# A change to a kernel

A Trainium2 kernel in Tile. Each change is traced through the code before it is run; then its result is given, and at the end why.

## The inputs

From the reference program:

~~~python
D_MODEL = 1024
BATCH = 1
SEQ = 256
DEPTH = 1
CHUNK = 64
N_META = 16
Q_BLOCK = 128
SB_HEADS = 8
SB_HEAD_DIM = 64
SB_WIDTH = SB_HEADS * SB_HEAD_DIM
MLA_HEADS = 8
MLA_Q_LORA = 384
MLA_KV_LORA = 256
MLA_NOPE = 64
MLA_ROPE = 32
MLA_V = 64
MLA_WIDTH = MLA_HEADS * MLA_V
ROPE_THETA = 10000.0
N_BRANCH = 2
IN_COLS = 3 * SB_WIDTH + MLA_Q_LORA + MLA_KV_LORA + MLA_ROPE + N_BRANCH * D_MODEL
D_FF = 2816
EPS = 1e-6
NEG_INF = -1e30
PAD_CHUNK_ID = 2 ** 30
N_HEADS = 8
HEAD_DIM = 64
ATTN_WIDTH = N_HEADS * HEAD_DIM
CONV_WIDTH = D_MODEL // 2
CONV_KERNEL = 31
N_EXPERTS = 32
TOP_K = 4
D_EXPERT = D_MODEL
SWIGLU_LIMIT = 7.0
SWIGLU_ALPHA = 1.702
MOE_BLOCK = 128
RMS_EPS = 1e-5
LN_EPS = 1e-5
N_MOD = 6
COL_SIZES = (CONV_WIDTH, CONV_WIDTH,
             ATTN_WIDTH, ATTN_WIDTH, ATTN_WIDTH,
             N_HEADS,
             D_MODEL, D_MODEL)
IN_COLS_2 = sum(COL_SIZES)
_drawn_inputs = setup_inputs
def setup_inputs(seed=0):
    out = dict(first_inputs(seed))
    for name, value in second_inputs(seed + 1).items():
        if name != "x":
            out[name + "_2"] = value
    return out
def setup_inputs(seed=0):
    import zlib
    import numpy as np
    out = dict(_drawn_inputs(seed))
    spreads = {}
    factors = {'ffn1_pre_g': 3.162,
     'ffn1_post_g': 4.167,
     'mix_pre_g': 2.759,
     'b_gate': 7.509,
     'q_norm_g': 8.0,
     'kv_norm_g': 8.0,
     'mix_post_g': 3.677,
     'ffn2_pre_g': 5.335,
     'ffn2_post_g': 7.506,
     'b_ada_2': 3.853,
     'norm1_g_2': 8.0,
     'conv_b_2': 55.12,
     'conv_ln_g_2': 38.978,
     'conv_ln_b_2': 64.0,
     'norm2_g_2': 3.195,
     'b_router_2': 29.313,
     'b_exp_in_2': 23.69,
     'b_exp_out_2': 64.0}
    for name, (base, spread) in spreads.items():
        noise = np.random.default_rng([zlib.crc32(name.encode()), seed]).standard_normal(out[name].shape)
        drawn = base * np.exp(spread * noise) if base else spread * noise
        out[name] = __import__('jax').numpy.asarray(drawn.astype(out[name].dtype))
    for name, factor in factors.items():
        out[name] = (out[name] * factor).astype(out[name].dtype)
    return out
~~~

## The kernel

This version passes the check below. Parts that the changes do not touch are left out, as marked.

~~~python
from contextlib import ExitStack
from itertools import cycle
import numpy as np
import concourse.bass as bass
import concourse.tile as tile
from concourse import mybir
from concourse._compat import with_exitstack
F32 = mybir.dt.float32
F32R = mybir.dt.float32r
U32 = mybir.dt.uint32
I32 = mybir.dt.int32
AF = mybir.ActivationFunctionType
ALU = mybir.AluOpType
AX = mybir.AxisListType
P = 128
NM = 16
TR = 256
T = TR + NM
D = 1024
DC = D // P
DFF = 2816
FC = DFF // P
NE = 32
FIX = 2
SL = 64
NEG = -1e30
SIG, EXP = "sigmoid_and_others", "natural_log_exp_and_others"
WT = 2048
RAW = 5
RAW2 = 6
FULL = 18
GW, GMAX = 4, 5
XB = 2
YG, YB = 3, 4
ADA0 = 5
AB = 3
_PAR = [
# ... lines 38 to 43 left out
_PCOL = {}
# ... lines 45 to 48 left out
NPAR = _n + 1 + NE
_CONST = [("ident", P), ("tri", P), ("utri", P), ("cmask", P), ("iota", P), ("fold", P), ("iota2", P), ("half", 2)]
_CCOL = {}
# ... lines 52 to 55 left out
NCONST = _n
def _constants():
    c = np.zeros((P, NCONST), np.float32)
    i = np.arange(P)
    def put(name, v):
        c[:, _CCOL[name]: _CCOL[name] + v.shape[1]] = v
# ... lines 62 to 65 left out
    put("iota", np.tile((i % SL)[None, :], (P, 1)))
    put("fold", (i[:, None] % SL == i[None, :] % SL).astype(np.float32))
    put("half", (i[:, None] // NM == np.array([1, 0])[None, :]).astype(np.float32))
    put("iota2", np.tile(i[None, :], (P, 1)))
    return c
def _rope_tables():
    pos = np.concatenate([np.arange(NM, T), np.arange(NM)]).astype(np.float32)
    inv = (np.float32(10000.0) ** (-np.arange(16, dtype=np.float32) / np.float32(16))).astype(np.float32)
    ang = (pos[None, :] * inv[:, None]).astype(np.float32)
    cos, sin = np.cos(ang), np.sin(ang)
    return np.concatenate([np.tile(cos, (8, 1)), np.tile(np.concatenate([-sin, sin]), (4, 1))], axis=1).astype(np.float32)
def _tiles(f):
    def cut(w, k0, k1, c0, c1):
        return w[k0 * P:k1 * P, c0:c1].reshape(k1 - k0, P, c1 - c0).transpose(1, 0, 2)
    ada = ((cut(f["w_ada_2"][0], 4 * h, 4 * h + 4, 512 * g, 512 * g + 512)) for g in range(12) for h in range(2))
    def ffn(n):
        wg, wu, wd = (f[f"{n}_w_{x}"][0] for x in ("gate", "up", "down"))
        for g in range(FC // 2):
            yield cut(wg, 0, 8, 256 * g, 256 * g + 256)
            yield cut(wu, 0, 8, 256 * g, 256 * g + 256)
            if g >= ADA0:
                yield next(ada)
        for g in range(4):
            for k0, k1 in ((0, 8), (8, 16), (16, 22)):
                yield cut(wd, k0, k1, 256 * g, 256 * g + 256)
                if k0 == 0 and g <= ADA0 or k0 == 8 and g < ADA0 - 3:
                    yield next(ada)
# ... lines 93 to 132 left out
_DENSE = {
# ... lines 134 to 139 left out
_SHAPES = [t.shape[1:] for t in _tiles({n: np.broadcast_to(np.float32(0), (1,) + s) for n, s in _DENSE.items()})]
class K:
    def __init__(self, ctx, tc, a):
        nc = self.nc = tc.nc
        self.tc, self.a = tc, a
        self.cp = ctx.enter_context(tc.tile_pool(name="const", bufs=1, reuse_waits="tile"))
        self.wp = ctx.enter_context(tc.tile_pool(name="w", bufs=1, reuse_waits="tile"))
        self.pp = ctx.enter_context(tc.tile_pool(name="ps", bufs=1, space=bass.MemoryType.PSUM))
        cp = self.cp
        self.n_tile = 0
        self.places = cycle([self.raw])
        self.dense = ctx.enter_context(ExitStack())
        self.sp = self.dense.enter_context(tc.tile_pool(name="split", bufs=1, reuse_waits="tile"))
        self.background = []
        self.tables, self.specials = None, []
        self.xT = cp.tile([P, DC, T], F32, name="xT")
        self.par = cp.tile([P, NPAR], F32, name="par")
        self.con = cp.tile([P, NCONST], F32, name="con")
        def load_x(c, d):
            nc.sync.dma_start(out=self.xT[:, c:d], in_=a["xT"][:, c:d])
        nc.sync.dma_start(out=self.par[:, :DC], in_=a["par"][:, :DC])
        load_x(0, 2)
        self.ahead = [self.next_raw(2)]
        load_x(2, 5)
        self.ahead.append(self.next_raw())
        load_x(5, 8)
        nc.sync.dma_start(out=self.par[:, DC:], in_=a["par"][:, DC:])
        nc.sync.dma_start(out=self.con, in_=a["con"])
        def filled(name, v, n=1, dt=F32):
            t = cp.tile([P, n], dt, name=name)
            nc.vector.memset(t if dt == F32 else t.bitcast(F32), v)
            return t
        self.ones = filled("ones", 1.0, P)
        self.ones_r = filled("ones_r", 1.0, P, F32R)
        self.eps6 = filled("eps6", 1e-6)
        self.eps5 = filled("eps5", 1e-5)
        self.mod = cp.tile([P, 48], F32, name="mod")
        self.gm = cp.tile([P, 2, DC], F32, name="gm")
        self.ident = self.const("ident")
        f = cp.tile([P, DC * T], F32, name="f")
        self.f = f.rearrange("p (c t) -> p c t", c=DC)
        self.y = f[:, :DC * TR].rearrange("p (c t) -> p c t", c=DC)
    def pcol(self, name, i):
        c = _PCOL[name] + i
        return self.par[:, c:c + 1]
    def const(self, name):
        n = dict(_CONST)[name]
        return self.con[:, _CCOL[name]:_CCOL[name] + n]
    def psum(self):
        return self.pp.tile([P, 512], F32, tag="ps", name="ps", bufs=3)
    def psum2(self):
        return self.pp.tile([P, 512], F32, tag="at", name="at", bufs=5)
    def special(self, name, **kw):
        if self.tables == "loop":
            return self.nc.scalar.activation(**kw)
        dep = mybir.DependencyInfo(mybir.DependencyClass.NoSync, mybir.DependencyReason.DATA)
        if self.tables != name:
            t = self.nc.scalar.preload_act_table_set(name).ins
            for i in self.specials:
                self.tc.add_manual_dep(t, i, dep, reason="tables")
            self.tables, self.specials, self.preload = name, [], t.name
        i = self.nc.scalar.activation(**kw).ins
        self.tc.add_manual_dep(i, self.preload, dep, reason="tables")
        self.specials.append(i.name)
    def load(self, src, kc, n, parts=1, t=None):
        if t is None:
            t = next(self.places)()
        v = t[:, :kc * n].rearrange("p (k n) -> p k n", k=kc)
        q = -(-kc // parts)
        for i in range(0, kc, q):
            self.nc.sync.dma_start(out=v[:, i:i + q], in_=src[:, i:i + q])
        return v
    def raw(self):
        return self.wp.tile([P, WT], F32, tag="raw", name="raw", bufs=RAW)
    def next_raw(self, parts=1, t=None):
        i = self.n_tile
        self.n_tile += 1
        kc, n = _SHAPES[i]
        return self.load(self.a["dense"][i, :, :kc * n].rearrange("p (k n) -> p k n", k=kc), kc, n, parts, t)
    def split(self, v, pool=None):
# ... lines 220 to 223 left out
        for c in (slice(0, q), slice(q, kc)):
# ... lines 225 to 227 left out
            wh, wl = ((pool or self.sp).tile([P, WT // 2], F32R, name=t, tag=f"{t}{c.start}" if pool else t,
# ... lines 229 to 234 left out
    def weight(self):
        w = self.split(self.ahead.pop(0) if self.ahead else self.next_raw())
        for _ in range(self.per_tile):
            if self.background:
                with self.tc.high_priority(offset=-400):
                    self.background.pop(0)()
        return w
    per_tile = 0
    def chain(self, ps, lhs, rhs, kc, first=True, last=True):
        mm = self.nc.tensor.matmul
        for k in range(kc):
            lh, ll = lhs(k)
            rh, rl = rhs(k)
            mm(ps, lhsT=lh, rhs=rh, start=first and k == 0, stop=False)
            mm(ps, lhsT=lh, rhs=rl, start=False, stop=False)
            mm(ps, lhsT=ll, rhs=rh, start=False, stop=last and k == kc - 1)
    @staticmethod
    def cols(w, b):
        s = slice(b * P, b * P + P)
        return lambda k: w(k, s)
    @staticmethod
    def toks(h, l, n):
        return lambda k: (h[:, k, :n], l[:, k, :n])
    def split_act(self, x, h, l):
        return (self.nc.scalar.activation(out=h, in_=x, func=AF.Copy),
                self.nc.vector.tensor_tensor(out=l, in0=x, in1=h.bitcast(F32), op=ALU.subtract))
    def rstd_of(self, pool, r, ps, n, width, eps):
        if r is None:
            r = pool.tile([P, T], F32, tag="rstd", name="rstd", bufs=1)
        self.special(EXP, out=r[:, :n], in_=ps[:, :n], func=AF.Ln, scale=1.0 / width, bias=eps)
        self.special(EXP, out=r[:, :n], in_=r[:, :n], func=AF.Exp, scale=-0.5)
        return r[:, :n]
    def squares(self, pool, chunk, nch, n, tag="sq"):
        ps = self.psum2()
        for c in range(nch):
            sq = pool.tile([P, T], F32, tag=tag, name="sq", bufs=4)
            i = self.nc.scalar.activation(out=sq[:, :n], in_=chunk(c), func=AF.Square)
            if self.tables is None and c == 0:
                self.specials = [i.ins.name]
            self.nc.tensor.matmul(ps[:, :n], lhsT=self.ones, rhs=sq[:, :n], start=(c == 0), stop=(c == nch - 1))
        return ps
    def normed(self, chunk, nch, n, width, eps, gain, uh, ul, shift=None, each=None, ps=None):
        with self.tc.tile_pool(name="norm", bufs=1, reuse_waits="tile") as pool:
            self._normed(pool, chunk, nch, n, width, eps, gain, uh, ul, shift, each, ps)
    def _normed(self, pool, chunk, nch, n, width, eps, gain, uh, ul, shift, each, ps):
# ... lines 280 to 283 left out
        W = 1
        for c in range(0, nch, W):
            m = min(W, nch - c)
            u = pool.tile([P, W, T], F32, tag="u", name="u", bufs=4 if nch > 3 else 2)[:, :m, :n]
# ... lines 288 to 296 left out
            if each is not None:
                for i in range(m):
                    each(c + i, u[:, i])
    def evacuate(self, pool, ps, out, gain, c, nch, sums, half=1.0):
        self.nc.vector.tensor_scalar(out=out, in0=ps, scalar1=gain, scalar2=half, op0=ALU.mult, op1=ALU.mult)
        self.square(pool, ps, c, nch, sums)
    def square(self, pool, x, c, nch, sums, by_token=False):
# ... lines 304 to 306 left out
        mm = lambda sq, **kw: nc.tensor.matmul(total[:, :n], lhsT=self.ones, rhs=sq, **kw)
# ... lines 308 to 310 left out
        sq = pool.tile([P, T], F32, tag="sq1", name="sq1", bufs=2)[:, :n]
# ... lines 312 to 321 left out
    def sums(self, pool):
        return pool.tile([P, T], F32, tag="acc2", name="acc2", bufs=1), self.psum2()
    def opening(self, products, r, n, m, eps, gain, xh, xl, uh, ul, prev=None, shift=None):
        nc, xT = self.nc, self.xT
        with self.tc.tile_pool(name="open", bufs=1, reuse_waits="tile") as pool:
            if prev is not None:
                n0, total = prev
                rp = self.rstd_of(pool, pool.tile([P, T], F32, name="rp"), total, n0, D, self.eps6)
            sums = self.psum2()
            for c in range(DC):
                x = xT[:, c, :n]
                if prev is not None:
                    t = pool.tile([P, T], F32, tag="t", name="t", bufs=3)[:, :n0]
# ... lines 335 to 339 left out
                sq = pool.tile([P, T], F32, tag="sq", name="sq", bufs=3)[:, :n]
# ... lines 341 to 352 left out
            for c in range(DC):
                u = pool.tile([P, T], F32, tag="t", name="u", bufs=3)[:, :n]
# ... lines 355 to 361 left out
def ada_task(k):
    nc, cp = k.nc, k.cp
    sc = cp.tile([P, DC], F32, name="silu_c")
# ... lines 365 to 367 left out
    for g in range(12):
        acc = k.adap.tile([P, 512], F32, tag="acc", name="acc", bufs=1)
# ... lines 370 to 379 left out
        ah = k.adap.tile([P, 512], F32R, tag="acch", name="acch", bufs=1)
        al = k.adap.tile([P, 512], F32R, tag="accl", name="accl", bufs=1)
        k.split_act(acc, ah, al)
        ps = k.psum()
        nc.tensor.matmul(ps, lhsT=k.ones_r, rhs=ah, start=True, stop=False)
        nc.tensor.matmul(ps, lhsT=k.ones_r, rhs=al, start=False, stop=True)
# ... lines 386 to 390 left out
def ffn(k, name, n, ada, prev=None):
    nc, tc = k.nc, k.tc
    with tc.tile_pool(name=name, bufs=1, reuse_waits="tile") as fp:
        k.adap = fp
        uh = fp.tile([P, DC, T], F32R, name="uh")
        ul = fp.tile([P, DC, T], F32R, name="ul")
        hh = fp.tile([P, FC, T], F32R, name="hh")
        hl = fp.tile([P, FC, T], F32R, name="hl")
        r = fp.tile([P, T], F32, name="r")
        rhs = k.toks(uh, ul, n)
        for g in range(FC // 2):
# ... lines 402 to 407 left out
            for b in range(2):
                sg = fp.tile([P, T], F32, tag="sg", name="sg", bufs=3)[:, :n]
                if g == 0:
                    pg, pu = (ps[b][:, :n] for ps in (pgs, pus))
                    x = fp.tile([P, T], F32, tag="sg", name="xg", bufs=3)[:, :n]
# ... lines 413 to 439 left out
def stick_breaking(k, mp, qz, kT, vn, yh, yl):
# ... lines 441 to 445 left out
    def strict(nm, x):
        q, base = {"A": (P - NM, NM - 1), "B": (P, -1), "C": (NM, -1)}[nm]
        d = pair(x)[:, :, 0:q]
        nc.gpsimd.affine_select(out=d, in_=d, pattern=[[0, 2], [1, q]], compare_op=ALU.is_ge,
                                fill=0.0, base=base, channel_multiplier=-1)
    for c in range(4):
        zs, nl, sm = {}, {}, {}
        for i, (nm, r, q0, o) in enumerate(blocks):
# ... lines 454 to 458 left out
            z, e, n = (mp.tile([P, w], F32, tag=x + nm, name=x + nm, bufs=2)[:r] for x in "zen")
# ... lines 460 to 469 left out
        mm = nc.tensor.matmul
# ... lines 471 to 476 left out
        at = {}
        for nm, r, q0, o in blocks:
            nc.vector.tensor_tensor(out=zs[nm], in0=zs[nm], in1=sm[nm], op=ALU.subtract)
            t = mp.tile([P, width[nm]], F32, tag="e" + nm, name="a" + nm, bufs=2)[:r]
# ... lines 481 to 483 left out
        py = psum()
# ... lines 485 to 490 left out
def values(k, uh, ul, w, nk, ncol, vn, col, meta=NM):
    nc = k.nc
    for b, (o, m) in enumerate(((0, P), (P, P), (TR, meta))[:vn.shape[1]]):
        ps = k.psum()
        k.chain(ps[:m, :ncol], lambda j: (uh[:, j, o:o + m], ul[:, j, o:o + m]), lambda j: w(j, slice(0, ncol)), nk)
        nc.scalar.activation(out=vn[:m, b, col:col + ncol], in_=ps[:m, :ncol], func=AF.Copy)
def mixer1(k, prev):
    nc, tc, psum, xT = k.nc, k.tc, k.psum, k.xT
    with ExitStack() as es:
        mp = es.enter_context(tc.tile_pool(name="m1", bufs=1, reuse_waits="tile"))
        uh2 = mp.tile([P, DC, NM + T], F32R, name="muh")
        ul2 = mp.tile([P, DC, NM + T], F32R, name="mul")
        uh, ul = uh2[:, :, NM:], ul2[:, :, NM:]
        r256, r272 = k.toks(uh, ul, TR), k.toks(uh, ul, T)
        yh = mp.tile([P, 4, TR], F32R, name="yh")
        yl = mp.tile([P, 4, TR], F32R, name="yl")
        mh = mp.tile([P, 4, TR], F32R, name="mh")
        ml = mp.tile([P, 4, TR], F32R, name="ml")
        gt = mp.tile([P, 16, TR], F32, name="gt")
        def gates(i):
            for g in range(4 * i, 4 * i + 4):
                w = k.weight()
                for b in range(2):
                    ps = psum()
                    k.chain(ps[:, :TR], k.cols(w, b), r256, DC)
                    nc.vector.tensor_scalar(out=gt[:, 2 * g + b], in0=ps[:, :TR], scalar1=k.pcol("b_gate", 2 * g + b),
                                            scalar2=None, op0=ALU.add)
            sigmoids(k, gt, i)
        with ExitStack() as sb:
            sp = sb.enter_context(tc.tile_pool(name="sb", bufs=1, reuse_waits="tile"))
            qz = sp.tile([P, 4, 2, TR], F32, name="qz")
            nc.gpsimd.memset(qz[64:128, :, 0, :], 0.0)
            nc.gpsimd.memset(qz[0:64, :, 1, :], 0.0)
            r = sp.tile([P, T], F32, name="r")
            ws = [k.weight() for _ in range(2)]
            pss = [p() for p in (k.psum, k.psum2) for _ in range(2)]
            with tc.tile_pool(name="x1", bufs=1, reuse_waits="tile") as xp:
                xh = xp.tile([P, DC, TR], F32R, name="xh")
                xl = xp.tile([P, DC, TR], F32R, name="xl")
                r = k.opening([(ws[i // 2], i % 2, pss[i][:, :TR]) for i in range(4)], r, T, TR, k.eps6,
                              lambda c: k.pcol("mix_pre_g", c), xh, xl, uh, ul, prev)
            sp = sb.enter_context(tc.tile_pool(name="sb1", bufs=1, reuse_waits="tile"))
            kT = sp.tile([P, 4, T], F32, name="kT")
            vn = sp.tile([P, 3, 512], F32, name="vn")
# ... lines 535 to 552 left out
        with tc.tile_pool(name="mla", bufs=1, reuse_waits="tile") as lp:
# ... lines 554 to 557 left out
        op = es.enter_context(tc.tile_pool(name="m1o", bufs=1, reuse_waits="tile"))
# ... lines 559 to 566 left out
def sigmoids(k, gt, i):
    for g in range(2 * i, 2 * i + 2):
        k.special(SIG, out=gt[:, 4 * g:4 * g + 4], in_=gt[:, 4 * g:4 * g + 4], func=AF.Sigmoid)
def branch(k, gt, i, yh, yl, uh=None, ul=None, halves=(0, 1)):
    nc = k.nc
    for g in halves:
        w = k.weight()
        for b in range(4):
            j = 4 * g + b
            ps = k.psum()
            k.chain(ps[:, :TR], k.cols(w, b), k.toks(yh, yl, TR), 4)
            nc.vector.tensor_tensor(out=gt[:, 8 * i + j], in0=ps[:, :TR], in1=gt[:, 8 * i + j], op=ALU.mult)
            if i:
                nc.vector.tensor_tensor(out=gt[:, j], in0=gt[:, j], in1=gt[:, 8 + j], op=ALU.add)
                k.split_act(gt[:, j], uh[:, j, :TR], ul[:, j, :TR])
def latent(k, mp, lp, uh, ul, mh, ml):
# ... lines 583 to 585 left out
    q = lp.tile([96, 8, TR], F32, name="q96")
    kk = lp.tile([96, 8, T + NM], F32, name="k96")
    v2 = lp.tile([P, 3, 512], F32, name="v2")
    with tc.tile_pool(name="mla0", bufs=1, reuse_waits="tile") as tp:
        rt = tp.tile([P, 2, T], F32, name="rt")
        nc.scalar.dma_start(out=rt, in_=k.a["rope"])
        cq = tp.tile([P, 3, TR], F32, name="cq")
        ckv = tp.tile([P, 2, T], F32, name="ckv")
        krT = tp.tile([P, T], F32, name="krT")
# ... lines 595 to 602 left out
        ps = psum()
# ... lines 604 to 611 left out
        def rope(x, n):
            sw = tp.tile([P, T], F32, tag="rsw", name="rsw", bufs=1)
            t = tp.tile([P, T], F32, tag="rt1", name="rt1", bufs=2)
            nc.vector.stream_shuffle(out=sw[:, :n], in_=x, mask=swap)
            nc.vector.tensor_tensor(out=t[:, :n], in0=x, in1=rt[:, 0, :n], op=ALU.mult)
            nc.vector.tensor_tensor(out=sw[:, :n], in0=sw[:, :n], in1=rt[:, 1, :n], op=ALU.mult)
            nc.vector.tensor_tensor(out=t[:, :n], in0=t[:, :n], in1=sw[:, :n], op=ALU.add)
            return t
# ... lines 620 to 623 left out
        cqh = tp.tile([P, 3, TR], F32R, name="cqh")
        cql = tp.tile([P, 3, TR], F32R, name="cql")
        k.normed(lambda c, d: cq[:, c:d], 3, TR, 384, k.eps6, None, cqh, cql, ps=tq[1])
        ckh = tp.tile([P, 2, T + NM], F32R, name="ckh")
        ckl = tp.tile([P, 2, T + NM], F32R, name="ckl")
# ... lines 629 to 638 left out
        for r in range(2):
            ps = psum()
            k.chain(ps[:, :TR], k.cols(w, r), k.toks(cqh, cql, TR), 3)
            xr = tp.tile([P, TR], F32, tag="xr", name="xr", bufs=1)
# ... lines 643 to 655 left out
    with tc.tile_pool(name="mla1", bufs=1, reuse_waits="tile") as tp:
        scale = 96.0 ** -0.5
        blocks = ((272, 144, 0, 416), (0, 272, NM, 256))
        for c in range(4):
            py = k.psum2()
            for j in range(2):
                h = 2 * c + j
                ps = k.psum2()
                p = tp.tile([P, 416], F32, tag="p", name="p", bufs=AB)
                st = tp.tile([P, 4], F32, tag="st", name="st", bufs=AB)
# ... lines 666 to 674 left out
                pT = tp.tile([P, 640], F32, tag="pT", name="pT", bufs=AB)
# ... lines 676 to 685 left out
def softmax(k, ps, p, st, blocks, scale, row=None):
# ... lines 687 to 702 left out
def modulation(k):
    nc, mod = k.nc, k.mod
    b0 = _PCOL["b_ada_2"]
    nc.vector.tensor_tensor(out=mod, in0=mod, in1=k.par[:, b0:b0 + 48], op=ALU.add)
    for i, (n, s) in enumerate((("norm1_g_2", 8), ("norm2_g_2", 32))):
        g0 = _PCOL[n]
        nc.vector.scalar_tensor_tensor(out=k.gm[:, i], in0=mod[:, s:s + 8], scalar=1.0, in1=k.par[:, g0:g0 + 8],
                                       op0=ALU.add, op1=ALU.mult)
def mixer2(k, prev):
    nc, tc, psum, xT = k.nc, k.tc, k.psum, k.xT
    with tc.tile_pool(name="m2", bufs=1, reuse_waits="tile") as mp:
        uh = mp.tile([P, DC, TR], F32R, name="muh")
        ul = mp.tile([P, DC, TR], F32R, name="mul")
        rhs = k.toks(uh, ul, TR)
        ch = mp.tile([P, 4, TR], F32R, name="ch")
        cl = mp.tile([P, 4, TR], F32R, name="cl")
        yh = mp.tile([P, 4, TR], F32R, name="yh")
        yl = mp.tile([P, 4, TR], F32R, name="yl")
        gt = mp.tile([P, 16, TR], F32, name="gt")
        with ExitStack() as es:
            conv = es.enter_context(tc.tile_pool(name="conv", bufs=1, reuse_waits="tile"))
            ap = conv.tile([P, 4, 30 + TR], F32, name="ap")
            ac = conv.tile([P, 4, TR], F32, name="ac")
            nc.gpsimd.memset(ap[:, :, 0:30], 0.0)
            r = conv.tile([P, T], F32, name="r")
            col = conv.tile([P, 4], F32, name="col")
            ws = [k.weight() for _ in range(2)]
            pss = [p() for p in (k.psum, k.psum2) for _ in range(2)]
            with tc.tile_pool(name="x2", bufs=1, reuse_waits="tile") as xp:
                xh = xp.tile([P, DC, TR + 2], F32R, name="xh")
                xl = xp.tile([P, DC, TR + 2], F32R, name="xl")
# ... lines 734 to 740 left out
            for g in range(2):
                w = k.weight()
                for b in range(2):
                    ps = psum()
                    k.chain(ps[:, :TR], k.cols(w, b), rhs, DC)
                    s = mp.tile([P, T], F32, tag="sg", name="sgate", bufs=2)
                    k.special(SIG, out=s[:, :TR], in_=ps[:, :TR], func=AF.Sigmoid)
                    nc.vector.tensor_tensor(out=ap[:, 2 * g + b, 30:], in0=ap[:, 2 * g + b, 30:], in1=s[:, :TR], op=ALU.mult)
            def tap(c, j):
                w, x = k.pcol("conv_w_2", 4 * j + c), ap[:, c, j:j + TR]
                if j == 0:
                    nc.vector.tensor_scalar(out=ac[:, c], in0=x, scalar1=w, scalar2=k.pcol("conv_b_2", c),
                                            op0=ALU.mult, op1=ALU.add)
                else:
                    nc.vector.scalar_tensor_tensor(out=ac[:, c], in0=x, scalar=w, in1=ac[:, c], op0=ALU.mult, op1=ALU.add)
            k.background = [lambda c=c, j=j: tap(c, j) for c in range(4) for j in range(31)]
            k.per_tile = 14
            with tc.tile_pool(name="fox", bufs=1, reuse_waits="tile") as fp:
                forgetting(k, fp, uh, ul, yh, yl)
            for g in range(8):
                w = k.weight()
                for b in range(2):
# ... lines 763 to 779 left out
            for c in range(4):
                nc.vector.scalar_tensor_tensor(out=ac[:, c], in0=ac[:, c], scalar=k.pcol("conv_ln_g_2", c), in1=r,
                                               op0=ALU.mult, op1=ALU.mult)
                s = mp.tile([P, T], F32, tag="sg", name="ssig", bufs=2)
# ... lines 784 to 788 left out
        wr = k.next_raw(t=mp.tile([P, DC * NE], F32, name="wr"))
        lg, cb = [k.psum2() for _ in range(3)], k.cp.tile([P, NE], F32, name="cb")
        ps, sh = psum(), k.y[:, 0:4].rearrange("p c (b t) -> p (c b) t", b=2)
# ... lines 792 to 812 left out
def forgetting(k, fp, uh, ul, yh, yl):
    nc, psum = k.nc, k.psum2
    rhs = k.toks(uh, ul, TR)
    q = fp.tile([65, 8, TR], F32, name="fq")
    kT = fp.tile([65, 8, TR], F32, name="fk")
    vn = fp.tile([P, 2, 512], F32, name="fv")
    F = fp.tile([8, TR], F32, name="F")
    nF = fp.tile([8, TR], F32, name="nF")
    Fq = fp.tile([P, 2, 8], F32, name="Fq")
    nc.gpsimd.memset(q[64:65], 1.0)
    w = k.weight()
    ps = psum()
    k.chain(ps[:, :TR], k.cols(w, 0), rhs, DC)
    f, e = (fp.tile([8, TR], F32, name=n) for n in ("flog", "fexp"))
# ... lines 827 to 836 left out
    ps = psum()
# ... lines 838 to 853 left out
    for c in range(4):
        py = psum()
        for j in range(2):
            h = 2 * c + j
            ps = psum()
            p = fp.tile([P, 384], F32, tag="p", name="p", bufs=AB)
            st = fp.tile([P, 4], F32, tag="st", name="st", bufs=AB)
# ... lines 861 to 870 left out
            pT = fp.tile([P, 384], F32, tag="pT", name="pT", bufs=AB)
            nc.scalar.activation(out=pT, in_=ps[:, 0:384], func=AF.Copy)
            s = slice(64 * j, 64 * j + 64)
            v = slice(h * 64, h * 64 + 64)
            nc.tensor.matmul(py[s, 0:256], lhsT=vn[:, 0, v], rhs=pT[:, 0:256], start=True, stop=False)
            nc.tensor.matmul(py[s, 128:256], lhsT=vn[:, 1, v], rhs=pT[:, 256:384], start=False, stop=True)
        k.split_act(py[:, :TR], yh[:, c], yl[:, c])
def moe(k, out, scores):
    nc, tc, psum, psum2, xT = k.nc, k.tc, k.psum, k.psum2, k.xT
    mm = nc.tensor.matmul
    ident = k.ident
    with ExitStack() as es:
        gp = es.enter_context(tc.tile_pool(name="tok", bufs=1, reuse_waits="tile"))
        h2h = gp.tile([P, 2, D], F32R, name="h2h")
        h2l = gp.tile([P, 2, D], F32R, name="h2l")
        G = gp.tile([P, 2, NE], F32, name="G")
        pos = gp.tile([P, 2, NE], F32, name="pos")
        GT = gp.tile([NE, TR], F32, name="GT")
        cnt = gp.tile([P, NE], F32, name="cnt")
        b2 = gp.tile([NE, D], F32, name="b2")
        mp = es.enter_context(tc.tile_pool(name="moe", bufs=1, reuse_waits="tile"))
        y = k.y
        b1 = k.par[:, _PCOL["b_exp_in_2"]:_PCOL["b_exp_in_2"] + 16 * NE]
        we = k.a["we"]
        def gather(src, n, sl=SL):
            w = n * sl
            hot = mp.tile([P, 2, GMAX * SL], F32R, tag="hot", name="hot", bufs=1)
            io = k.const("iota")[:, :SL] if sl == SL else k.const("iota2")
            for tb in range(2):
                nc.vector.tensor_tensor(out=hot[:, tb, :w].rearrange("p (n s) -> p n s", n=n),
                                        in0=io.unsqueeze(1).to_broadcast([P, n, sl]),
                                        in1=src(tb).unsqueeze(2).to_broadcast([P, n, sl]), op=ALU.is_equal)
            x = mp.tile([P, DC, GMAX * SL], F32, tag="xg", name="xg", bufs=XB)[:, :, :w]
            m = 2 if 2 * w <= 512 else 1
            for c in range(0, DC, m):
                ps = psum2()
                for i in range(m):
                    s = slice((c + i) * P, (c + i) * P + P)
                    for j, (h, tb) in enumerate(((h2h, 0), (h2h, 1), (h2l, 0), (h2l, 1))):
                        mm(ps[:, i * w:i * w + w], lhsT=h[:, tb, s], rhs=hot[:, tb, :w], start=(j == 0), stop=(j == 3))
                nc.scalar.activation(out=x[:, c:c + m], in_=ps[:, :m * w].rearrange("p (c s) -> p c s", c=m), func=AF.Copy)
            return x
        def scatter(col, gcol, sl):
            hg = mp.tile([P, 2, P], F32, tag="hg", name="hg", bufs=1)
            ps = psum2()
            for tb in range(2):
                nc.vector.tensor_scalar(out=hg[:, tb], in0=k.const("iota" if sl == SL else "iota2"), scalar1=col(tb),
                                        scalar2=None, op0=ALU.is_equal)
                nc.tensor.transpose(ps[:, tb * P:tb * P + P], hg[:, tb], ident)
            C = mp.tile([P, TR], F32R, tag="C", name="C", bufs=YB)
            nc.scalar.activation(out=C, in_=ps[:, :TR], func=AF.Copy)
            for tb in range(2):
                mm(ps[:, 511:512], lhsT=hg[:, tb], rhs=gcol(tb), start=(tb == 0), stop=(tb == 1))
            gs = mp.tile([P, 1], F32, tag="gs", name="gs", bufs=YB)
            nc.vector.tensor_copy(out=gs, in_=ps[:, 511:512])
            return C, gs
        def expert(x, sl, b1, w):
            half = sl == SL
            u = [mp.tile([P, DC * SL], F32, tag="u", name="u", bufs=2) for _ in range(1 if half else 2)]
# ... lines 930 to 934 left out
            chunk = lambda c: us[c // 4][:, c % 4]
            def product(pss, x, w, q):
                for j in range(2):
                    for m in range(2):
                        o = pss[0][m * SL:m * SL + SL] if half else pss[m]
                        mm(o, lhsT=x(2 * q + j), rhs=w[:, 2 * j + m], start=(q == 0 and j == 0), stop=(q == 3 and j == 1))
            def banks():
                return [psum() for _ in range(1 if half else 2)]
            def first(p):
                pss = banks()
                for q in range(4):
                    product(pss, lambda c: x[:, c], w(4 * p + q), q)
                return pss
            def turn(p, pss):
                hs, pt = [], []
                for ps in pss:
                    t = mp.tile([P, 512], F32, tag="hs", name="hs", bufs=3)
# ... lines 952 to 958 left out
                gu = mp.tile([P, 8, P], F32, tag="gu", name="gu", bufs=1)
# ... lines 960 to 971 left out
                s = mp.tile([P, 4, sl], F32, tag="s" if half else "hs", name="s", bufs=2 if half else 3)
# ... lines 973 to 986 left out
            if half:
                ys = [mp.tile([P, 512], F32R, tag=f"y{m}", name=f"y{m}", bufs=YB) for m in range(2)]
                for m, t in enumerate(ys):
                    h, l = (slice(SL * i, SL * i + SL) for i in (m, 1 - m))
                    nc.scalar.activation(out=t[h], in_=pss[0][h], func=AF.Copy, scale=gs[h])
                    nc.vector.scalar_tensor_tensor(out=t[l], in0=pss[0][h], scalar=gs[h], in1=t[h].bitcast(F32),
                                                   op0=ALU.mult, op1=ALU.subtract)
            else:
                ys = [mp.tile([P, 512], F32, tag=f"y{m}", name=f"yf{m}", bufs=YB) for m in range(2)]
                for t, ps in zip(ys, pss):
                    nc.scalar.activation(out=t, in_=ps, func=AF.Copy, scale=gs)
            yield lambda c: [(ys[c // 4][:, c % 4 * P:c % 4 * P + P], not half)]
        after = mybir.DependencyInfo(mybir.DependencyClass.NoSync, mybir.DependencyReason.DATA)
        def terms(c, yc):
            return [(l, C.bitcast(F32) if exact else C) for ys, C in yc for l, exact in ys(c)]
        def add(ps, c):
            for i in range(2):
                x = xT[:, c + i, :TR]
                nc.vector.scalar_tensor_tensor(out=x, in0=ps[:, 256 * i:256 * i + 256], scalar=k.mod[:, 40 + c + i:41 + c + i],
                                               in1=x, op0=ALU.mult, op1=ALU.add)
        def combine(yc):
            for c in range(0, DC, 2):
                ps = psum2()
                for i in range(2):
                    ts = terms(c + i, yc)
                    for j, (l, r) in enumerate(ts):
                        mm(ps[:, 256 * i:256 * i + 256], lhsT=l, rhs=r, start=(j == 0), stop=(j == len(ts) - 1))
                add(ps, c)
        def finish():
            total = psum()
            sqs = []
            for c in range(0, DC, 2):
                sq = mp.tile([P, 2, TR], F32, tag="hs", name="sq", bufs=3)
                t = nc.scalar.activation(out=sq, in_=xT[:, c:c + 2, :TR], func=AF.Square)
                sqs.append(sq)
                if c and c < DC - 2:
                    nc.vector.tensor_tensor(out=sqs[0], in0=sqs[0], in1=sq, op=ALU.add)
            for x in (sqs[0], sq):
                nc.vector.tensor_tensor(out=x[:, 0], in0=x[:, 0], in1=x[:, 1], op=ALU.add)
                mm(total[:, :TR], lhsT=k.ones, rhs=x[:, 0], start=(x is not sq), stop=(x is sq))
            with tc.issue_after(t.ins):
                for c in range(DC - 2):
                    nc.scalar.activation(out=y[:, c], in_=xT[:, c, :TR], func=AF.Copy, scale=k.pcol("final_g_2", c))
            r = k.rstd_of(mp, None, total, TR, D, k.eps5)
            for c in range(0, DC, 2):
                d = y[:, c:c + 2]
                if c < DC - 2:
                    nc.vector.tensor_tensor(out=d, in0=d, in1=r.unsqueeze(1).to_broadcast([P, 2, TR]), op=ALU.mult)
                else:
                    for i in range(c, c + 2):
                        nc.vector.scalar_tensor_tensor(out=y[:, i], in0=xT[:, i, :TR], scalar=k.pcol("final_g_2", i), in1=r,
                                                       op0=ALU.mult, op1=ALU.mult)
                (nc.sync, nc.scalar)[c // 2 % 2].dma_start(out=out[:, c:c + 2], in_=d)
        four = lambda w: w.rearrange("p (k n) -> p k n", k=4)
        fixed = lambda e: (lambda t: k.load(four(we[e, t]), 4, 512))
        at = lambda e: (lambda t: k.load(four(we[bass.ds(e, 1), t].rearrange("e p w -> (e p) w")), 4, 512))
        visits = [(SL, b1[:, 16 * e:16 * e + 16], e, lambda tb, e=e: pos[:, tb, e:e + 1], lambda tb, e=e: G[:, tb, e:e + 1])
                  for e in range(FIX)]
        def start(v, x):
            sl, bias, e, col, gcol = visits[v]
            if isinstance(e, int):
                w = fixed(e)
            else:
                w = at(nc.values_load(e, engines=(mybir.EngineType.SP,), min_val=0, max_val=NE - 1))
            return expert(x, sl, bias, w)
        ring = [k.raw] * RAW + [lambda: mp.tile([P, WT], F32, tag="raw2", name="raw", bufs=RAW2)] * RAW2
        k.places = cycle(ring)
        xs = {}
        def fill(v):
            if v == FULL:
                xs[v] = gather(visits[v][3], 1, P)
                return
            i = v - FIX - (v > FULL)
            m = min(GW, FULL - v) if v < FULL else NE - v if NE - v <= GMAX else GW
            x = gather(lambda tb: o.posr[:, tb, i:i + m], m)
            for j in range(m):
                xs[v + j] = x[:, :, j * SL:j * SL + SL]
        with tc.tile_pool(name="route", bufs=1, reuse_waits="tile", side="right") as rp:
            h2, gates = route(k, rp, *scores, h2h, h2l, G, pos, GT, cnt)
            h2()
            x = gather(lambda tb: pos[:, tb, 0:FIX], FIX)
            for v in range(FIX):
                xs[v] = x[:, :, v * SL:v * SL + SL]
            gates()
        nc.scalar.dma_start(out=b2, in_=k.a["b2"])
        with tc.block(name="experts", schedule_with_timeline_sim=True):
            yc, pend = [(lambda c: [(b2[:, c * P:c * P + P], True)], GT)], None
            for v in range(NE):
# ... lines 1075 to 1079 left out
                if v == 0:
                    o = order(k, mp, G, pos, cnt, b1)
                    for i in range(NE - FIX - 1):
                        visits.append((SL, o.b1r[:, i], o.idI[0:1, i:i + 1], lambda tb, i=i: o.posr[:, tb, i:i + 1],
                                       lambda tb, i=i: o.gr[:, tb, i:i + 1]))
                    visits.insert(FULL, (P, o.b1m, o.mI[0:1, 0:1], lambda tb: o.posm[:, tb:tb + 1], lambda tb: o.gm[:, tb:tb + 1]))
                if v + 1 < NE and v + 1 not in xs:
                    fill(v + 1)
                next(gen)
                sl, _, _, col, gcol = visits[v]
                C, gs = scatter(col, gcol, sl)
                next(gen)
                if v == NE - 1:
                    pss = [psum2() for _ in range(0, DC, 2)]
                    for i, ps in enumerate(pss):
                        once = None
                        for h in range(2):
                            for l, r in terms(2 * i + h, yc):
                                t = mm(ps[:, 256 * h:256 * h + 256], lhsT=l, rhs=r, start=once is None, stop=False).ins
                                if once:
                                    tc.add_manual_dep(t, once, after, reason="the first of a bank")
                                once = once or t.name
                yc.append((gen.send(gs), C))
                if v % YG == YG - 1 and v < NE - 1:
                    pend, yc = yc, []
                if v == 10:
                    more = overflow(k, mp, G, pos, cnt, o)
            for i, ps in enumerate(pss):
                ts = [(h, t) for h in range(2) for t in terms(2 * i + h, yc[-1:])]
                for j, (h, (l, r)) in enumerate(ts):
                    mm(ps[:, 256 * h:256 * h + 256], lhsT=l, rhs=r, start=False, stop=j == len(ts) - 1)
                add(ps, 2 * i)
            finish()
        eI, nI, posO, gO = more
        k.tables = "loop"
        n_more = nc.values_load(nI[0:1, 0:1], min_val=0, max_val=15)
        with tc.For_i(0, n_more, 1) as j:
            e = nc.values_load(eI[0:1, bass.ds(j, 1)], min_val=0, max_val=NE - 1)
            pj = mp.tile([P, 2, 1], F32, tag="pj", name="pj", bufs=1)
            gj = mp.tile([P, 2, 1], F32, tag="gj", name="gj", bufs=1)
            bj = mp.tile([P, 16], F32, tag="bj", name="bj", bufs=1)
# ... lines 1121 to 1132 left out
def order(k, mp, G, pos, cnt, b1):
# ... lines 1134 to 1137 left out
    m8 = mp.tile([P, 8], F32, name="c8")
    i8 = mp.tile([P, 8], U32, name="ci8")
    m = mp.tile([P, 1], F32, name="m")
# ... lines 1141 to 1144 left out
    o.mI = mp.tile([1, 1], I32, name="mI")
    o.idI = mp.tile([1, n], I32, name="idI")
    k.nc.vector.tensor_copy(out=o.mI, in_=m[0:1])
    lo = mp.tile([P, n], F32, name="lo")
    hi = mp.tile([P, n], F32, name="hi")
# ... lines 1150 to 1153 left out
    o.hot = mp.tile([P, NE], F32, name="mhot")
    v.tensor_scalar(out=o.hot, in0=iota[:, :NE], scalar1=m, scalar2=None, op0=ALU.is_equal)
    t0 = mp.tile([P, 2, NE], F32, name="ot0")
    t1 = mp.tile([P, 2, NE], F32, name="ot1")
    res = []
    for name, x in (("pos", pos), ("g", G)):
        r = mp.tile([P, 2, n], F32, name=name + "r")
        one = mp.tile([P, 2], F32, name=name + "m")
# ... lines 1162 to 1170 left out
    o.b1r = mp.tile([P, n, 16], F32, name="b1r")
    o.b1m = mp.tile([P, 16], F32, name="b1m")
    t = mp.tile([P, 512], F32, tag="hs", name="b1t", bufs=3)
# ... lines 1174 to 1182 left out
def route(k, rp, total, pl, cb, h2h, h2l, G, pos, GT, cnt):
    nc, psum = k.nc, k.psum
    mm = nc.tensor.matmul
# ... lines 1186 to 1188 left out
    rt = k.rstd_of(rp, rp.tile([P, 2], F32, name="rt"), pl[2], 2, D, k.eps5)
# ... lines 1190 to 1192 left out
    lg = rp.tile([P, 2, NE], F32, name="lg")
# ... lines 1194 to 1196 left out
    m8 = rp.tile([P, 2, 8], F32, name="m8")
    i8 = rp.tile([P, 2, 8], U32, name="i8")
    idx = rp.tile([P, 2, 4], F32, name="idx")
    g4 = rp.tile([P, 2, 4], F32, name="g4")
    st = rp.tile([P, 4], F32, name="gst")
# ... lines 1202 to 1205 left out
    M = rp.tile([P, 2, NE], F32, name="M")
    oh = rp.tile([P, 8, NE], F32, name="oh")
# ... lines 1208 to 1211 left out
    ps = psum()
# ... lines 1213 to 1217 left out
    def h2():
        for c in range(DC):
            ps = psum()
            for tb in range(2):
                nc.tensor.transpose(ps[:, tb * P:tb * P + P], u[:, c, tb * P:tb * P + P], ident)
            v = ps[:, :TR].rearrange("p (b d) -> p b d", b=2)
            s = slice(c * P, c * P + P)
            k.split_act(v, h2h[:, :, s], h2l[:, :, s])
# ... lines 1226 to 1234 left out
        ps = psum()
# ... lines 1236 to 1238 left out
        ps = psum()
# ... lines 1240 to 1243 left out
def overflow(k, mp, G, pos, cnt, o):
    nc = k.nc
    iota = k.const("iota")
    nb = mp.tile([P, NE], F32, name="nb")
    t32 = mp.tile([P, NE], F32, name="t32")
    inc = mp.tile([P, NE], F32, name="inc")
    ind = mp.tile([P, 512], F32, tag="hs", name="ind", bufs=3).rearrange("p (j e) -> p j e", j=16)
    tmp = mp.tile([P, 512], F32, tag="hs", name="tmp", bufs=3).rearrange("p (j e) -> p j e", j=16)
    eF = mp.tile([P, 16], F32, name="eF")
    kF = mp.tile([P, 16], F32, name="kF")
    eI = mp.tile([1, 16], I32, name="eI")
    nI = mp.tile([1, 1], I32, name="nI")
    posO = mp.tile([P, 2, 16], F32, name="posO")
    gO = mp.tile([P, 2, 16], F32, name="gO")
    v = nc.vector
    v.tensor_scalar(out=nb, in0=cnt, scalar1=SL + 0.5, scalar2=None, op0=ALU.is_gt)
    v.tensor_tensor(out=t32, in0=nb, in1=o.hot, op=ALU.mult)
    v.tensor_tensor(out=nb, in0=nb, in1=t32, op=ALU.subtract)
    for m in (2, 3):
        v.tensor_scalar(out=t32, in0=cnt, scalar1=m * SL + 0.5, scalar2=None, op0=ALU.is_gt)
        v.tensor_tensor(out=nb, in0=nb, in1=t32, op=ALU.add)
    v.memset(t32, 0.0)
    nc.vector.tensor_tensor_scan(out=inc, data0=nb, data1=t32, initial=0.0, op0=ALU.add, op1=ALU.add)
    v.tensor_tensor(out=nb, in0=inc, in1=nb, op=ALU.subtract)
    nc.vector.tensor_copy(out=nI, in_=inc[0:1, NE - 1:NE])
    row = lambda x: x.unsqueeze(1).to_broadcast([P, 16, NE])
    jj = iota[:, 0:16].unsqueeze(2).to_broadcast([P, 16, NE])
    nc.vector.tensor_tensor(out=ind, in0=jj, in1=row(nb), op=ALU.is_ge)
    nc.vector.tensor_tensor(out=tmp, in0=jj, in1=row(inc), op=ALU.is_lt)
    v.tensor_tensor(out=ind, in0=ind, in1=tmp, op=ALU.mult)
    def pick(o, x):
        v.tensor_tensor(out=tmp, in0=ind, in1=x, op=ALU.mult)
        nc.vector.tensor_reduce(out=o, in_=tmp, axis=AX.X, op=ALU.add)
    pick(eF, row(iota[:, :NE]))
    nc.vector.tensor_copy(out=eI, in_=eF[0:1])
    v.tensor_tensor(out=nb, in0=nb, in1=o.hot, op=ALU.subtract)
    pick(kF, row(nb))
    v.tensor_tensor(out=kF, in0=iota[:, 0:16], in1=kF, op=ALU.subtract)
    v.tensor_scalar(out=kF, in0=kF, scalar1=1.0, scalar2=float(SL), op0=ALU.add, op1=ALU.mult)
    for tb in range(2):
        pick(posO[:, tb], row(pos[:, tb]))
        v.tensor_tensor(out=posO[:, tb], in0=posO[:, tb], in1=kF, op=ALU.subtract)
        pick(gO[:, tb], row(G[:, tb]))
    return eI, nI, posO, gO
@with_exitstack
def tile_blocks(ctx, tc, a, out):
    k = K(ctx, tc, a)
    ada = ada_task(k)
    prev = ffn(k, "ffn1", T, ada)
    prev = mixer1(k, prev)
    prev = ffn(k, "ffn2", TR, ada, prev)
    modulation(k)
    scores = mixer2(k, prev)
    k.dense.close()
    moe(k, out, scores)
# ... lines 1299 to 1319 left out
def kernel(**inputs):
# ... lines 1321 to 1324 left out
    a = {n[3:-5]: nc.dram_tensor(n, v.shape, mybir.dt.from_np(v.dtype), kind="ExternalInput").ap()
         for n, v in arrays.items()}
    out = nc.dram_tensor("out_0_dram", (P, DC, TR), F32, kind="ExternalOutput").ap()
# ... lines 1328 to 1333 left out
~~~

## The check

Each version is built for the chip and then run in the instruction-level simulator with its race detector on. The run must end, and the outputs must be finite and agree with the reference within bounds. A version can fail by a data race, a semaphore race, a deadlock, NaN or inf, wrong values, a read of memory that it has not written, or a refusal by the build. The simulator fills memory that was never written with NaN and refuses most reads of bytes that still belong to an earlier tile. Tile gives a tile its slot at its first write; tiles of one tag take their slots in the order in which the code first writes them, while other ready work may be reordered; a deadlock over slots is found when the kernel is built. The race detector takes semaphore waits and drains, with what follows from them, as order. Queue order serves between TensorE's matmuls and transposes, except in the row-tile case below; on another engine it does not order a compute instruction's write after an earlier compute instruction's read, whatever the distance. It also counts as data races, when nothing orders them, two engines on one PSUM bank and 32-partition quadrant, reads included; two matmuls from different row tiles of one tiling mode into one bank and quadrant; and two Pool instructions in which different Q7 cores both read or both write the same 16 partitions, the cores being counted from each operand's start partition. A wait on an engine's compute instruction covers its earlier compute instructions. Most reads of SBUF or PSUM bytes last written under another tensor's name are refused, padding included.

## Change 1, to the kernel above

~~~diff
--- before.py
+++ after.py
@@ -21,17 +21,18 @@
 DFF = 2816
 FC = DFF // P
 NE = 32
-FIX = 2
+FIX = 3
 SL = 64
 NEG = -1e30
 SIG, EXP = "sigmoid_and_others", "natural_log_exp_and_others"
 WT = 2048
 RAW = 5
-RAW2 = 6
-FULL = 18
-GW, GMAX = 4, 5
+EARLY = 4
+RAW2 = 4
+FULL = 19
+GW = 4
 XB = 2
-YG, YB = 3, 4
+YB = 2
 ADA0 = 5
 AB = 3
 _PAR = [
@@ -141,7 +142,7 @@
 class K:
     def __init__(self, ctx, tc, a):
         nc = self.nc = tc.nc
-        self.tc, self.a = tc, a
+        self.tc, self.a, self.ctx = tc, a, ctx
         self.cp = ctx.enter_context(tc.tile_pool(name="const", bufs=1, reuse_waits="tile"))
         self.wp = ctx.enter_context(tc.tile_pool(name="w", bufs=1, reuse_waits="tile"))
         self.pp = ctx.enter_context(tc.tile_pool(name="ps", bufs=1, space=bass.MemoryType.PSUM))
@@ -178,6 +179,7 @@
         self.ident = self.const("ident")
         f = cp.tile([P, DC * T], F32, name="f")
         self.f = f.rearrange("p (c t) -> p c t", c=DC)
+        self.f_place = lambda: f[:, :WT]
         self.y = f[:, :DC * TR].rearrange("p (c t) -> p c t", c=DC)
     def pcol(self, name, i):
         c = _PCOL[name] + i
@@ -207,7 +209,7 @@
         v = t[:, :kc * n].rearrange("p (k n) -> p k n", k=kc)
         q = -(-kc // parts)
         for i in range(0, kc, q):
-            self.nc.sync.dma_start(out=v[:, i:i + q], in_=src[:, i:i + q])
+            self.last_load = self.nc.sync.dma_start(out=v[:, i:i + q], in_=src[:, i:i + q]).ins
         return v
     def raw(self):
         return self.wp.tile([P, WT], F32, tag="raw", name="raw", bufs=RAW)
@@ -757,8 +759,13 @@
             k.per_tile = 14
             with tc.tile_pool(name="fox", bufs=1, reuse_waits="tile") as fp:
                 forgetting(k, fp, uh, ul, yh, yl)
+            pool = k.ctx.enter_context(tc.tile_pool(name="early", bufs=1, reuse_waits="tile", side="right"))
+            k.early = [pool.tile([P, WT], F32, name=f"raw{i}") for i in range(EARLY)]
+            k.first = []
             for g in range(8):
                 w = k.weight()
+                if g % 2 and len(k.first) < EARLY:
+                    k.first.append(expert_tile(k, 0, len(k.first), k.early[len(k.first)]))
                 for b in range(2):
                     ps = psum()
                     k.chain(ps[:, :TR], k.cols(w, b), rhs, DC)
@@ -875,6 +882,8 @@
             nc.tensor.matmul(py[s, 0:256], lhsT=vn[:, 0, v], rhs=pT[:, 0:256], start=True, stop=False)
             nc.tensor.matmul(py[s, 128:256], lhsT=vn[:, 1, v], rhs=pT[:, 256:384], start=False, stop=True)
         k.split_act(py[:, :TR], yh[:, c], yl[:, c])
+def expert_tile(k, e, t, place=None):
+    return k.load(k.a["we"][e, t].rearrange("p (k n) -> p k n", k=4), 4, 512, t=place)
 def moe(k, out, scores):
     nc, tc, psum, psum2, xT = k.nc, k.tc, k.psum, k.psum2, k.xT
     mm = nc.tensor.matmul
@@ -891,16 +900,15 @@
         mp = es.enter_context(tc.tile_pool(name="moe", bufs=1, reuse_waits="tile"))
         y = k.y
         b1 = k.par[:, _PCOL["b_exp_in_2"]:_PCOL["b_exp_in_2"] + 16 * NE]
-        we = k.a["we"]
         def gather(src, n, sl=SL):
             w = n * sl
-            hot = mp.tile([P, 2, GMAX * SL], F32R, tag="hot", name="hot", bufs=1)
+            hot = mp.tile([P, 2, GW * SL], F32R, tag="hot", name="hot", bufs=1)
             io = k.const("iota")[:, :SL] if sl == SL else k.const("iota2")
             for tb in range(2):
                 nc.vector.tensor_tensor(out=hot[:, tb, :w].rearrange("p (n s) -> p n s", n=n),
                                         in0=io.unsqueeze(1).to_broadcast([P, n, sl]),
                                         in1=src(tb).unsqueeze(2).to_broadcast([P, n, sl]), op=ALU.is_equal)
-            x = mp.tile([P, DC, GMAX * SL], F32, tag="xg", name="xg", bufs=XB)[:, :, :w]
+            x = mp.tile([P, DC, GW * SL], F32, tag="xg", name="xg", bufs=XB)[:, :, :w]
             m = 2 if 2 * w <= 512 else 1
             for c in range(0, DC, m):
                 ps = psum2()
@@ -996,7 +1004,6 @@
                 for t, ps in zip(ys, pss):
                     nc.scalar.activation(out=t, in_=ps, func=AF.Copy, scale=gs)
             yield lambda c: [(ys[c // 4][:, c % 4 * P:c % 4 * P + P], not half)]
-        after = mybir.DependencyInfo(mybir.DependencyClass.NoSync, mybir.DependencyReason.DATA)
         def terms(c, yc):
             return [(l, C.bitcast(F32) if exact else C) for ys, C in yc for l, exact in ys(c)]
         def add(ps, c):
@@ -1037,9 +1044,10 @@
                         nc.vector.scalar_tensor_tensor(out=y[:, i], in0=xT[:, i, :TR], scalar=k.pcol("final_g_2", i), in1=r,
                                                        op0=ALU.mult, op1=ALU.mult)
                 (nc.sync, nc.scalar)[c // 2 % 2].dma_start(out=out[:, c:c + 2], in_=d)
-        four = lambda w: w.rearrange("p (k n) -> p k n", k=4)
-        fixed = lambda e: (lambda t: k.load(four(we[e, t]), 4, 512))
-        at = lambda e: (lambda t: k.load(four(we[bass.ds(e, 1), t].rearrange("e p w -> (e p) w")), 4, 512))
+        def fixed(e):
+            return lambda t: k.first.pop(0) if e == 0 and k.first else expert_tile(k, e, t)
+        def at(e):
+            return lambda t: k.load(k.a["we"][bass.ds(e, 1), t].rearrange("e p (k n) -> (e p) k n", k=4), 4, 512)
         visits = [(SL, b1[:, 16 * e:16 * e + 16], e, lambda tb, e=e: pos[:, tb, e:e + 1], lambda tb, e=e: G[:, tb, e:e + 1])
                   for e in range(FIX)]
         def start(v, x):
@@ -1047,17 +1055,18 @@
             if isinstance(e, int):
                 w = fixed(e)
             else:
-                w = at(nc.values_load(e, engines=(mybir.EngineType.SP,), min_val=0, max_val=NE - 1))
+                with tc.issue_after(k.last_load):
+                    w = at(nc.values_load(e, engines=(mybir.EngineType.SP,), min_val=0, max_val=NE - 1))
             return expert(x, sl, bias, w)
-        ring = [k.raw] * RAW + [lambda: mp.tile([P, WT], F32, tag="raw2", name="raw", bufs=RAW2)] * RAW2
-        k.places = cycle(ring)
+        k.places = cycle([k.raw] * RAW + [lambda: mp.tile([P, WT], F32, tag="raw2", name="raw", bufs=RAW2)] * RAW2
+                         + [k.f_place] + [lambda t=t: t for t in k.early])
         xs = {}
         def fill(v):
             if v == FULL:
                 xs[v] = gather(visits[v][3], 1, P)
                 return
             i = v - FIX - (v > FULL)
-            m = min(GW, FULL - v) if v < FULL else NE - v if NE - v <= GMAX else GW
+            m = min(GW, (FULL if v < FULL else NE) - v)
             x = gather(lambda tb: o.posr[:, tb, i:i + m], m)
             for j in range(m):
                 xs[v + j] = x[:, :, j * SL:j * SL + SL]
@@ -1089,26 +1098,10 @@
                 sl, _, _, col, gcol = visits[v]
                 C, gs = scatter(col, gcol, sl)
                 next(gen)
-                if v == NE - 1:
-                    pss = [psum2() for _ in range(0, DC, 2)]
-                    for i, ps in enumerate(pss):
-                        once = None
-                        for h in range(2):
-                            for l, r in terms(2 * i + h, yc):
-                                t = mm(ps[:, 256 * h:256 * h + 256], lhsT=l, rhs=r, start=once is None, stop=False).ins
-                                if once:
-                                    tc.add_manual_dep(t, once, after, reason="the first of a bank")
-                                once = once or t.name
-                yc.append((gen.send(gs), C))
-                if v % YG == YG - 1 and v < NE - 1:
-                    pend, yc = yc, []
+                pend, yc = yc + [(gen.send(gs), C)], []
                 if v == 10:
                     more = overflow(k, mp, G, pos, cnt, o)
-            for i, ps in enumerate(pss):
-                ts = [(h, t) for h in range(2) for t in terms(2 * i + h, yc[-1:])]
-                for j, (h, (l, r)) in enumerate(ts):
-                    mm(ps[:, 256 * h:256 * h + 256], lhsT=l, rhs=r, start=False, stop=j == len(ts) - 1)
-                add(ps, 2 * i)
+            combine(pend)
             finish()
         eI, nI, posO, gO = more
         k.tables = "loop"
~~~

### Trace

1. The hunks in the diff's order:
 - Constants: `FIX` 2→3, `RAW2` 6→4, `FULL` 18→19, `YB` 4→2, `EARLY = 4` added, `YG` and `GMAX` gone.
 - `K.__init__`: `self.ctx`, and `self.f_place`, a view of the first 2048 columns of the const tile `f`.
 - `load`: records `self.last_load`.
 - `mixer2`: a right-side pool "early" with four [P, 2048] tiles, filled in the `range(8)` loop.
 - `expert_tile`: new helper, SP DMA.
 - `gather`: `hot` and `xg` sized by `GW` (256 columns, formerly 320).
 - `fixed`/`at`/`start`: pop of `k.first`, one combined rearrange, and `issue_after` around `values_load`.
 - Ring: 5 raw + 4 raw2 + 1 `f` + 4 early = 14 places.
 - `fill`: the last-group rule.
 - Expert loop: combination per visit, and the special last-visit accumulation removed.

2. Visit indices. With FIX=3, `range(NE - FIX - 1)` appends 28 visits. `visits` has 3+28=31 entries, and the insert at index 19 gives 32. Index 3 is i=0, index 18 is i=15, index 19 is FULL and index 20 is i=16. `fill(3)`: i=0, m=min(4,16)=4, covering 3..6; then 7, 11 and 15, the last covering 15..18. `fill(19)` takes the P branch. `fill(20)`: i=20-3-1=16, m=min(4,12)=4; then 24, and finally 28 with i=24, m=4, reading posr 24..27. This matches n=28 exactly. The left-out lines of `order` that choose the full expert cannot be checked; `visits` uses the same FIX constant.

3. Gather shapes. The fixed group: w=3*64=192, m=2 since 384≤512; columns 0..191 and 192..383 of one bank. A four-group: w=256, m=2, 512 columns, exactly a bank. FULL: w=128. `hot` holds 256 columns, so the largest w fits; the overflow loop's `pj` has one column. The two groups in a bank run one after the other (four matmuls, then four), so the second `start` clears bits of a finished group only. Within bounds.

4. `xg` slots with XB=2: visits 0..2 use slot 0, `fill(3)` at v=2 slot 1. From visit 3 on, the matmuls that read a group do not depend on the next fill, so a fill that needs their slot can wait for them.

5. Could YB=2 starve C, gs or y? Visit 0 leaves `pend = [(b2, GT), (y0, C0)]`, `yc = []`. Visit 1 makes C1 and y1 in the second slots. C2 at visit 2 needs C0 released, which needs `combine(pend)` of visit 0's list. The lines just after `for v` (1075–1079) are left out. In the earlier version `pend` was produced at v=2, 5, ... with no printed consumer before being overwritten, so those hidden lines must combine it at the start of a visit. Then only visits v-1 and v are live: two slots. After v=31, `pend` holds only visit 31 and `combine(pend)` follows; b2 enters once, with visit 0. Each visit is added once to xT.

6. Removed block: the five-bank `pss` accumulation and its manual dependencies belonged only to the kept-open groups. `combine` uses one bank per pair, starting i=1 after i=0's last matmul. The same helper served `pend` before, and its VectorE read in `add` is a tracked access of the same tile. The block held no wait that another part uses.

7. Early tiles: who writes before the first read? At g=1,3,5,7, `k.first.append(expert_tile(k, 0, len(k.first), ...))` loads tiles 0,1,2,3, all 2048 columns, under names raw0..raw3. The view [P,4,512] is kept. In `moe`, `first(0)` calls `w(4*p+q)` for q=0..3, so `pop(0)` yields tiles in matching order; afterwards `k.first` is empty and `expert_tile(k, 0, 4)` draws from the ring. Tile orders the PE read after the DMA.

8. Ring trips. Expert 0's tile 4 goes to raw, then 5 raw, 4 raw2, `f`, then early raw0: ten loads before the first early reuse, whose DMA waits on the PE reads of expert 0. `lambda t=t: t` binds each tile. A cycle would need a load waiting on a reader that needs a later load; each place's former reader belongs to 14 loads earlier, so none appears. The raw slots shared with the dense phase are released by the earlier splits.

9. `f` as a weight place: `f[:, :WT]` and `k.y` are the same 2048 columns of one tile, so names agree. `mixer2` writes `sh` there, and `route`/`h2` (its source lines partly left out) is traced before the first expert load. `finish` writes y after the last visits; the WAR against PE reads and WAW against the SP DMA are tracked. In the overflow loop, ring loads may overwrite y after its output DMA has read it; `finish`, whenever called again, rewrites all eight chunks: c<6 by the ScalarE copy, 6 and 7 by VectorE. The loop's remaining lines are left out.

10. `issue_after(k.last_load)`: at v=3 the last load is an expert-2 tile, on SP, the engine of `values_load`, traced earlier in the same block. The edge points backward. `idI` comes from `order` at v=0, which needs no load of visit 3 or later. No cycle. `"e p (k n) -> (e p) k n"` with e=1, k=4 is the earlier two-step view in one; the DMA still has 128 partitions first.

11. Pool order. "early" sits on the right side and on `ctx`; `conv`, `m2` and `split` close on the left; `route` opens and closes on the right above it. On exit "early" closes before w and const. Consistent stacks.

12. Space in `moe`. Added: 32768. Saved: raw2 16384, y0/y1 8192, C 2048, xg 4096, hot 512 = 31232, plus small `order` tables. Growth is about 1.4 KiB. From printed tiles: const about 25.8 KB, w 40960, early 32768, tok 22144, mp about 84.5 KB, about 206.2 KB in all, plus about 2 KB for `route`, against the Trainium skill's ≈208 KiB usable. It fits on the printed lines, with about 5.5 KB spare.

13. Space in `mixer2`. Early's 32768 replaces "fox", whose tiles come to q 8192 + kT 8192 + vn 4096 + four 1024 rows + p 4608 + pT 4608 + small, about 33.9 KB. The sum is thus not above the fox peak; `mixer1`'s `latent` peak is about 172 KB plus split, against about 170 plus split here.

14. Weighing. No certain fault was found. The riskiest new access is the SP load into `f[:, :WT]` shared with y; the common tile `f` closes it through tracked dependencies. The remaining doubts are the hidden combine position and the narrow space margin. Forecast: the version should pass.

Verdict before the run: it passes the check (chance of passing: 80 in 100).

### Result

The version passed the check. It also gave the right result on a Trainium2 chip.

## Why change 1 passed

A near version deadlocked:

~~~text
DeadlockException: Deadlock detected!
Tile raw_10100 (needed by I-10101, InstDMACopy from kernel.py::212) is waiting for a slot of tag 'early' of pool 'early' (bufs=4); all of that tag's slots are held by raw_8669, raw_8795, raw_8921, raw_9047.
Tile hot_10940 (needed by I-10941, InstTensorTensor from kernel.py::908) is waiting for a slot of tag 'hot' (without tag= or offset=, a tile's tag is its name) of pool 'moe' (bufs=1); all of that tag's slots are held by hot_10283.
[cut]
~~~

From that version to this one:

~~~diff
--- before.py
+++ after.py
@@ -761,10 +761,10 @@
                 forgetting(k, fp, uh, ul, yh, yl)
             pool = k.ctx.enter_context(tc.tile_pool(name="early", bufs=1, reuse_waits="tile", side="right"))
-            k.early = lambda: pool.tile([P, WT], F32, tag="early", name="raw", bufs=EARLY)
+            k.early = [pool.tile([P, WT], F32, name=f"raw{i}") for i in range(EARLY)]
             k.first = []
             for g in range(8):
                 w = k.weight()
                 if g % 2 and len(k.first) < EARLY:
-                    k.first.append(expert_tile(k, 0, len(k.first), k.early()))
+                    k.first.append(expert_tile(k, 0, len(k.first), k.early[len(k.first)]))
                 for b in range(2):
                     ps = psum()
@@ -1060,5 +1060,5 @@
             return expert(x, sl, bias, w)
         k.places = cycle([k.raw] * RAW + [lambda: mp.tile([P, WT], F32, tag="raw2", name="raw", bufs=RAW2)] * RAW2
-                         + [k.f_place] + [k.early] * EARLY)
+                         + [k.f_place] + [lambda t=t: t for t in k.early])
         xs = {}
         def fill(v):
~~~

The riskiest place is reuse of the early weight storage. The kernel allocates four tiles once, `k.early = [pool.tile([P, WT], F32, name=f"raw{i}") for i in range(EARLY)]`, and the ring returns those same tiles through `[lambda t=t: t for t in k.early]`. A later expert load then rewrites an existing tile after its tracked readers. It asks for no new slot.

The near version made a new tile of tag 'early' on each call, with `bufs=EARLY`, 4. Its message shows the consequence: raw_10100, needed by the DMA copy I-10101, waits for a slot while raw_8669, raw_8795, raw_8921 and raw_9047 hold all four. Those are likely the expert 0 tiles loaded in `mixer2`, and raw_10100 likely a ring load. hot_10940 waits on hot_10283, likely behind it.

The message settles that the slots were never given back. Why their release could not be placed is not printed, and the message is cut. The expert readers are the same in both versions, so the difference lies in slot release against ordinary dependencies on a fixed tile. That Tile gives a slot at the first write is the checker's rule. The deadlock arose in the build, so that version gave no program for a chip.

The trace in hindsight. Step 8 decided it: "`lambda t=t: t` binds each tile". It saw no cycle but did not ask how fixed tiles differ from rotating slots, so the real risk was only partly closed.

False steps. Step 6: "five-bank `pss` accumulation"; `range(0, DC, 2)` gives four. Step 8: "each place's former reader belongs to 14 loads earlier"; not on the first trip, when the ten raw, raw2 and `f` places follow no expert load. Step 9: `route`/`h2` "is traced before the first expert load"; four expert loads are traced in `mixer2`; what holds is that the first load into `f` comes later. Step 12: "about 5.5 KB spare"; its own figures, about 212,800 bytes (≈208 KiB) less about 206.2 KB and about 2 KB, leave about 4.6 KB.

Steps 2, 5, 6, 9, 10, 12 and 13 rested partly on left-out lines; in step 6, no earlier call of `combine` on `pend` is printed. The pass settles for this version the doubts over space and over whether the hidden lines combine `pend` in time; it does not show where they do.

To carry over. When a prefetch buffer filled in one phase joins a later load ring, check whether each turn asks for a new slot of a full tag or rewrites a tile already placed; the same readers do not make the two equal for the builder.
